# A change to a kernel

A Trainium2 kernel in raw Bass. Each change is traced through the code before it is run; then its result is given, and at the end why.

## The inputs

From the reference program:

~~~python
D_MODEL = 1024
BATCH = 1
SEQ = 256
DEPTH = 2
MOBA_HEADS = 8
HEAD_DIM = D_MODEL // MOBA_HEADS
ROT_DIM = HEAD_DIM // 4
ROPE_THETA = 500000.0
MOBA_BLOCK = 256
MOBA_TOPK = 3
MOBA_Q_CHUNK = 32
DSA_HEADS = 8
DSA_KV_HEADS = 2
DSA_TOPK_MAX = 256
DSA_Q_CHUNK = 128
IDX_HEADS = 8
IDX_DIM = 64
IDX_ROT_DIM = IDX_DIM // 4
D_FF = -(-8 * D_MODEL // (3 * 256)) * 256
MOBA_W = MOBA_HEADS * HEAD_DIM
DSA_QW = DSA_HEADS * HEAD_DIM
DSA_KVW = DSA_KV_HEADS * HEAD_DIM
IDX_QW = IDX_HEADS * IDX_DIM
IN_SIZES = (MOBA_W, MOBA_W, MOBA_W, DSA_QW, DSA_KVW, DSA_KVW, IDX_QW, IDX_DIM, IDX_HEADS, D_MODEL, D_MODEL)
N_IN = 3 * MOBA_W + DSA_QW + 2 * DSA_KVW + IDX_QW + IDX_DIM + IDX_HEADS + 2 * D_MODEL
N_MOD = 6
NORM_EPS = 1e-6
NEG_INF = -1e30
kernel_name = "hybrid_moba_dsa_gated_block"
_drawn_inputs = setup_inputs
def setup_inputs(seed: int = 0) -> dict:
    key = jax.random.key(seed)
    ks = jax.random.split(key, 16)
    f32 = jnp.float32
    x = jax.random.normal(ks[0], (BATCH, SEQ, D_MODEL), f32)
    c = jax.random.normal(ks[1], (BATCH, D_MODEL), f32)
    offset = jax.random.randint(ks[2], (BATCH, 1), 0, 4096, dtype=jnp.int32)
    positions = (offset + jnp.arange(SEQ, dtype=jnp.int32)[None, :]).astype(jnp.int32)
    def nrm(k, shape, fan_in):
        return jax.random.normal(k, shape, f32) * (fan_in ** -0.5)
    def gain(k):
        return 1.0 + 0.05 * jax.random.normal(k, (DEPTH, D_MODEL), f32)
    return {
        "x": x,
        "c": c,
        "positions": positions,
        "w_ada": nrm(ks[3], (DEPTH, D_MODEL, N_MOD * D_MODEL), D_MODEL),
        "b_ada": 0.01 * jax.random.normal(ks[4], (DEPTH, N_MOD * D_MODEL), f32),
        "g_pre_mix": gain(ks[5]),
        "g_post_mix": gain(ks[6]),
        "w_in": nrm(ks[7], (DEPTH, D_MODEL, N_IN), D_MODEL),
        "w_out": nrm(ks[8], (DEPTH, D_MODEL, D_MODEL), D_MODEL),
        "g_pre_ffn": gain(ks[9]),
        "g_post_ffn": gain(ks[10]),
        "w_gate": nrm(ks[11], (DEPTH, D_MODEL, D_FF), D_MODEL),
        "w_up": nrm(ks[12], (DEPTH, D_MODEL, D_FF), D_MODEL),
        "w_down": nrm(ks[13], (DEPTH, D_FF, D_MODEL), D_FF),
    }
def setup_inputs(seed=0):
    import zlib
    import numpy as np
    out = dict(_drawn_inputs(seed))
    spreads = {}
    factors = {}
    for name, (base, spread) in spreads.items():
        noise = np.random.default_rng([zlib.crc32(name.encode()), seed]).standard_normal(out[name].shape)
        drawn = base * np.exp(spread * noise) if base else spread * noise
        out[name] = __import__('jax').numpy.asarray(drawn.astype(out[name].dtype))
    for name, factor in factors.items():
        out[name] = (out[name] * factor).astype(out[name].dtype)
    return out
~~~

## The kernel

This version passes the check below. Parts that the changes do not touch are left out, as marked.

~~~python
from contextlib import ExitStack
import numpy as np
import concourse.bass as bass
from concourse import mybir
P = 128
D = 1024
SEQ = 256
DEPTH = 2
TT = SEQ // P
KT = D // P
DH = 128
HALF = DH // 4 // 2
IH, IDH = 8, 64
IHALF = IDH // 4 // 2
FF = 2816
N_TOP = SEQ // 4
THETA = 500000.0
EPS = 1e-6
NEG = -1e30
TAKEN = -3e38
SCALE = DH ** -0.5
KV_HEADS = 2
UNIT = 2048
SMALL = IDH + IH
HALF_QI = IH * IDH // 2
FIRST_COLS = (SMALL + HALF_QI, HALF_QI)
N_CHUNK = 15
FIRST_HEAD = 3
HEAD_CHUNKS = ([(False, h) for h in range(4)] + [(True, 0), (False, 4), (True, 2), (False, 5)]
               + [(True, 4), (False, 6), (True, 6), (False, 7)])
N_FF = FF // 256
OUT_UNIT = 1 + 2 * (N_CHUNK - 1)
FFN_UNIT = OUT_UNIT + KT // 2
UNITS = FFN_UNIT + 3 * N_FF
RAW, RING = 3, 5
PIECE = 1024
PARTS = 6
ADA_RING = 2
FIRST_RING = 3
FIRST_ORDER = ((0, False), (0, True), (1, False), (1, True), (2, False), (3, False), (2, True), (4, False),
               (5, False), (6, False), (3, True), (7, False), (4, True))
N_CONST = P + 3 * P + HALF
# ... lines 43 to 45 left out
ALU = mybir.AluOpType
ACT = mybir.ActivationFunctionType
SH1, SC1, GT1, SH2, SC2, GT2 = range(6)
def up_unit(j):
    return FFN_UNIT + (3 * j - 1 if j else 0)
def down_unit(j):
    return FFN_UNIT + (3 * j + 4 if j < N_FF - 1 else 3 * j + 2)
def chunk_units(l, c):
    if c > 1:
        return [2 * c - 1, 2 * c]
    return ([0, 2], [1])[c] if l == 0 else ([0, 1], [2])[c]
def unit_cols(l, u):
    return KT // 2 * FIRST_COLS[0] if u in chunk_units(l, 0) else UNIT
def two_pi_parts():
    rest, parts = 2 * np.pi, []
    for low in (9, 21, 33, 45):
        part = np.floor(rest * 2.0 ** low) / 2.0 ** low
        parts.append(float(part))
        rest -= part
    return parts
RSQRT_BITS = float(0x5F3759DF - 2 ** 22 - 2 ** 31)
NEWTON = 3
ROUND = 1.5 * 2.0 ** 23
PI_IN = 3.1415925
SPLITS = {2: [u + RING for u in (0, 1, 2)], 3: [u + RING for u in (3, 4)]} \
    | {s: [u + RING for u in chunk_units(0, s - 1)] for s in range(4, N_CHUNK + 1)} \
    | {N_CHUNK + 1: [OUT_UNIT + RING], N_CHUNK + 2: [OUT_UNIT + 1 + RING]}
MADE = [p for l in range(DEPTH) for p in (
    (l, GT1), (l, SC2), (l, SH2), (l, GT2), (l + 1, SC1), (l + 1, SH1))][:PARTS * DEPTH - 2]
MIX_PIECES = {1: (2, 0)} | {s: (1, 1) for s in (2, 3, 4)} | {s: (1, 0) for s in (5, 6, 7)} \
    | {s: (1, 1) for s in range(8, 14)} | {14: (1, 0)}
FIRST_PIECES = MIX_PIECES | {1: (0, 0), 9: (2, 1), 13: (2, 1)}
MIX_TABLES = ((8, 12), (5, 11))
def mix_pieces(l, s):
    return (MIX_PIECES if l else FIRST_PIECES).get(s, (0, 0))
TOP_STEPS = range(5, 5 + N_TOP // 16)
def ffn_pieces(l):
    if l + 1 < DEPTH:
        return (2, 3, 3, 2, 3, 2, 3, 2, 2, 2, 0), (4, 8)
    return (1, 1, 1, 1, 1, 1, 1, 1, 0, 0, 0), (9,)
def up_splits(j):
    ahead = [OUT_UNIT + 2 + RING, OUT_UNIT + 3 + RING] if j == 0 else [down_unit(j - 2) + RING] if j > 1 else []
    return ahead, [up_unit(j) + RING, up_unit(j) + 1 + RING]
FIRST_SPLIT = (0, 1, 3, 6)
FIRST_FILL = (30, 4, 4)
MIXER_FILL, FFN_FILL, TURN_FILL = 16, 23, 4
TURN_AT = 7
NORMS = [(-1, False, "x", t) for t in range(TT)] + [n for l in range(DEPTH) for n in (
    (l, mid, of, t) for mid in (True, False) for t in range(TT) for of in ("yx" if mid or l + 1 < DEPTH else "y"))]
OWN_NORMS = [n for n, (l, _, of, t) in enumerate(NORMS) if of == "x"]
POOL_NORMS = [n for n in range(len(NORMS)) if n not in OWN_NORMS]
def last_norm(n):
    return max((m for m in range(n) if NORMS[m][3] == NORMS[n][3]), default=None)
ATTENDED = [(dsa, h + b) for dsa, h in HEAD_CHUNKS for b in range(1 + dsa)]
HEADS = len(ATTENDED)
def hybrid_decoder_trunk(nc, x_in, c_in, pos_in, const_in, c_row, cols_in, ada_first, w_ada, b_ada, gains, w_stream, out):
    with ExitStack() as ctx:
        def sb(name, shape, dt=F32):
            return ctx.enter_context(nc.sbuf_tensor(name, shape, dt))
        def sem(name):
            return ctx.enter_context(nc.semaphore(name))
        ps = ctx.enter_context(nc.psum_tensor("ps", [P, 8, 512], F32))
        QKT, SCO, PTB, OUT = 4, 5, 6, 7
        sb("to_whole_kilobytes", [P, 224])
        raw = sb("raw", [P, RAW, UNIT])
        w_hi = sb("w_hi", [P, RING, UNIT], F32R)
        w_lo = sb("w_lo", [P, RING, UNIT], F32R)
        ada = sb("ada", [P, ADA_RING, PIECE])
        x = sb("x", [P, TT, D])
        t_hi = sb("t_hi", [P, KT, SEQ], F32R)
        t_lo = sb("t_lo", [P, KT, SEQ], F32R)
        m_hi = sb("m_hi", [P, 2, 2, SEQ], F32R)
        m_lo = sb("m_lo", [P, 2, 2, SEQ], F32R)
        mixed = sb("mixed", [P, TT, D])
        wide_t = sb("wide_t", [P, 4, D])
# ... lines 121 to 123 left out
        hbuf = pj[:, :, :, :].rearrange("p b t n -> p b (t n)")
        junk = hbuf[:, 2, :]
        kiw = sb("kiw", [P, TT, SMALL])
        kid = sb("kid", [P, TT, 2, IDH])
        kiT = sb("kiT", [P, SEQ])
        region = sb("region", [P, 4 * SEQ])
        c_rows = region[:, :]
        qiT = region[:, :].rearrange("p (b n) -> p b n", b=4)
        sx = region[:, 0:3 * P]
        prob = region[:, 3 * P:6 * P]
        qkT = sb("qkT", [P, 512])
        kbT = sb("kbT", [P, 512])
        vb = sb("vb", [P, TT, 256])
        relu = sb("relu", [P, 2, 3 * P])
        probT = relu[:, 0, :]
        ffn_s = relu[:, :, 0:256]
        score = sb("score", [P, 3 * P])
        keep = sb("keep", [P, 3 * P])
        ffn_m = sb("ffn_m", [P, TT, 256])
        rope_a, rope_b = ffn_m[:, 0, :], ffn_m[:, 1, :]
        const = sb("const", [P, N_CONST])
        ident = const[:, 0:P]
        causal = const[:, P:4 * P]
        inv_freq = const[:, 4 * P:4 * P + HALF]
        ones = sb("ones", [P, P])
        pos = sb("pos", [P, TT], I32)
        cT = sb("cT", [P, KT])
        cs = sb("cs", [P, KT])
        cols = sb("cols", [P, 3, KT])
        first_scale = sb("first_scale", [P, KT])
        first_shift = sb("first_shift", [P, 2, KT])
        posf = sb("posf", [P, TT])
        ang = sb("ang", [P, 7, TT, HALF])
        cos_t = sb("cos_t", [P, TT, 2 * HALF])
        sin_t = sb("sin_t", [P, TT, 2 * HALF])
        icos_t = sb("icos_t", [P, TT, 2 * IHALF])
        isin_t = sb("isin_t", [P, TT, 2 * IHALF])
        wis = sb("wis", [P, TT, IH])
        gtmp = kiT[:, :].rearrange("p (t n) -> p t n", t=TT)
        max8 = sb("max8", [P, 2, 8])
        ssq = sb("ssq", [P, TT])
        rstd = sb("rstd", [P, TT])
        rms = sb("rms", [P, TT, 2])
        nmax = sb("nmax", [P, 2, TT])
        rsum = sb("rsum", [P, 2, TT])
        rinv = sb("rinv", [P, TT])
        s_c = sem("c_landed")
        s_const = sem("const_landed")
        s_x = sem("x_landed")
        s_raw = [sem(f"raw_landed{i}") for i in range(RAW)]
        s_ada = [sem(f"ada_landed{i}") for i in range(ADA_RING)]
        s_bias = [sem(f"bias_landed{i}") for i in range(3)]
        s_cols = sem("columns_landed")
        s_first = [sem(f"first_block_landed{i}") for i in range(FIRST_RING)]
        s_gain = sem("gain_landed")
        s_out = sem("out_stored")
        s_zero = sem("sum_zeroed")
        s_shift = sem("shift_table")
# ... lines 182 to 202 left out
        s_ttr = sem("masked_min")
        s_gated = sem("head_gated")
        s_act_lo = sem("act_lo_split")
        s_h = sem("h_ready")
        s_xup = sem("x_updated")
        s_final = sem("half_result_ready")
        s_m = sem("m_ready")
        s_adause = sem("ada_used")
        s_table = sem("table_made")
        s_dve = sem("dve_chain")
        s_ones = sem("ones_set")
        s_mm = sem("projected")
        s_used = sem("unit_used")
        s_iT = sem("index_turned")
        s_qT = sem("qk_turned")
        s_logit = sem("index_logits")
        s_sco = sem("scores")
        s_prT = sem("prob_turned")
        s_av = sem("head_out")
        s_turn = sem("act_turned")
        s_y = sem("sublayer_out")
        s_up = sem("up_projected")
        s_c_row = sem("c_row_landed")
        s_c_rows = sem("silu_c_rows")
        s_mod = sem("first_scale_summed_and_x_turned")
        s_xn = sem("x_normed")
        s_first_sh = sem("first_shift_summed")
        s_first_cols = sem("first_scale_and_shift_ready")
        s_first_h = sem("first_h_made")
        s_first_hi = sem("first_hi_split")
        s_first_lo = sem("first_lo_split")
        N_MM, N_ROPE, N_QT, N_TURN, N_SPLIT = 2 * N_CHUNK, N_CHUNK, N_CHUNK - 2, 12 + 2 * N_FF, 12 + 2 * N_FF
        first_at = (mixed[:, :, :].rearrange("p t n -> p (t n)"),
                    wide_t[:, 0:2, :].rearrange("p t n -> p (t n)"), wide_t[:, 2:4, :].rearrange("p t n -> p (t n)"))
        def piece_at(n):
            return ada[:, n % ADA_RING, :], s_ada[n % ADA_RING], 16 * (n // ADA_RING + 1)
        def mm_no(c, t):
            return 2 * t + c + 1 if c < 2 else 2 * c + t + 1
        def turn_no(kind, i):
            return {"h1": -4, "mix": 0, "h2": 4, "m": 8}[kind] + i + 1
        def is_head(c):
            return FIRST_HEAD <= c < N_CHUNK
        def is_pair(c):
            return is_head(c) and HEAD_CHUNKS[c - FIRST_HEAD][0]
        def vhead(c, b=0):
            dsa, h = HEAD_CHUNKS[c - FIRST_HEAD]
            return ATTENDED.index((dsa, h + b))
        def last_head(c):
            return vhead(c, 1 if is_pair(c) else 0)
        used_units = [[chunk_units(l, c)[0] for c in range(N_CHUNK) if c != 1] + [OUT_UNIT + i for i in range(KT // 2 - 1)]
                      + sorted([up_unit(j) for j in range(N_FF)] + [down_unit(j) for j in range(N_FF - 1)])
                      for l in range(DEPTH)]
        N_USED = len(used_units[0])
        def inverse_rms(engine, link, t, done):
            u, y, e = rms[:, t, 0:1], rstd[:, t:t + 1], rms[:, t, 1:2]
            link(engine.tensor_scalar(u, ssq[:, t:t + 1], EPS, 0.5, ALU.add, ALU.mult))
            link(engine.tensor_scalar(y.bitcast(I32), u.bitcast(I32), -0.5, RSQRT_BITS, ALU.mult, ALU.add))
            for step in range(NEWTON):
                link(engine.tensor_scalar(e, y, u, y, ALU.mult, ALU.mult))
                ins = engine.tensor_scalar(y, e, 1.5, y, ALU.subtract, ALU.mult)
                if step < NEWTON - 1:
                    link(ins)
            ins.then_inc(done, 1)
        def wait_rstd(eng, n):
            if n in OWN_NORMS:
                eng.wait_ge(s_own_rstd, OWN_NORMS.index(n) + 1)
            else:
                eng.wait_ge(s_rstd, POOL_NORMS.index(n) + 1)
        def wait_multiplied(eng, U):
# ... lines 272 to 281 left out
            else:
                j = [up_unit(j) + 1 for j in range(N_FF)].index(u)
                eng.wait_ge(s_up, 2 * (l * N_FF + j) + 2)
        block = ctx.enter_context(nc.Block())
        @block.sync
        def _(sp):
            pieces = [0]
            def load_unit(l, u):
                U = l * UNITS + u
                if U >= DEPTH * UNITS:
                    return
                if U >= RAW:
                    sp.wait_ge(s_lo, U - RAW + 1)
                n = unit_cols(U // UNITS, U % UNITS)
                sp.dma_start(raw[:, U % RAW, 0:n], w_stream[U // UNITS, U % UNITS, :, 0:n]).then_inc(s_raw[U % RAW], 16)
            def load_pieces(count):
                for _ in range(count):
                    n = pieces[0]
                    l, part = MADE[n // KT]
                    dst, landed, _ = piece_at(n)
                    if n >= ADA_RING:
                        sp.wait_ge(s_adause, n - ADA_RING + 1)
                    k = n % KT
                    sp.dma_start(dst, w_ada[l, k * P:(k + 1) * P, part * D:(part + 1) * D]).then_inc(landed, 16)
                    pieces[0] += 1
            sp.dma_start(cT[:], c_in).then_inc(s_c, 16)
            sp.dma_start(x[:, :, :], x_in).then_inc(s_x, 16)
            sp.dma_start(c_rows, c_row.broadcast_to([P, D])).then_inc(s_c_row, 16)
            sp.dma_start(const[:], const_in).then_inc(s_const, 16)
            sp.dma_start(pos[:], pos_in).then_inc(s_const, 16)
            sp.dma_start(cols[:, :, :], cols_in).then_inc(s_cols, 16)
            for i, is_unit in FIRST_ORDER:
                if is_unit:
                    load_unit(0, i)
                    continue
                if i >= FIRST_RING:
                    sp.wait_ge(s_mod, i - FIRST_RING + 1)
                    sp.wait_ge(s_first_sh, i - FIRST_RING + 1)
                sp.dma_start(first_at[i % FIRST_RING], ada_first[i, :, :]).then_inc(s_first[i % FIRST_RING], 16)
            for l in range(DEPTH):
                if l:
# ... lines 323 to 345 left out
            sp.wait_ge(s_out, 2 * 16 * TT)
        @block.gpsimd
        def _(pool):
            links = [0]
            def link(ins):
                ins.then_inc(s_pool, 1)
                links[0] += 1
                pool.wait_ge(s_pool, links[0])
            zeroed = [0]
            def seed(buf, l, part, landed):
                nc.gpsimd.memset(buf[:, :], 0.0).then_inc(s_zero, 1)
                zeroed[0] += 1
                pool.wait_ge(s_zero, zeroed[0])
                pool.dma_start(buf[0:1, :], b_ada[l:l + 1, part * D:(part + 1) * D]).then_inc(landed, 16)
            def reduce(n, i):
                pool.wait_ge(s_adause, KT * (n + 1))
                nc.gpsimd.partition_all_reduce(acc[:, :], tables[i][:, :], P, bass.bass_isa.ReduceOp.add).then_inc(s_reduced, 1)
                pool.wait_ge(s_reduced, n + 1)
            def finish(n, i, l, which):
                reduce(n, i)
                pool.dma_start(tables[i][:, :], gains[which, l:l + 1, :].broadcast_to([P, D])).then_inc(s_gain, 16)
            def finish_shift(n, done):
                reduce(n, 2)
                nc.gpsimd.tensor_copy(shift_t[:, :], acc[:, :]).then_inc(s_shift, 1)
                pool.wait_ge(s_shift, done)
            def wait_norm_used(n):
                l, mid, of, t = NORMS[n]
                if of == "y":
                    pool.wait_ge(s_xup, 4 * l + (0 if mid else 2) + t + 1)
                elif l >= 0:
                    pool.wait_ge(s_h, 8 * l + (0 if mid else 4) + 2 * t + 2)
            def norm(n):
                if n in OWN_NORMS:
                    return
                t = NORMS[n][3]
                pool.wait_ge(s_sq, n + 1)
                if n > 1:
                    wait_norm_used(last_norm(n))
                inverse_rms(nc.gpsimd, link, t, s_rstd)
# ... lines 385 to 446 left out
        def _(act):
            def split_hi(l, u):
                U = l * UNITS + u
                if U >= DEPTH * UNITS:
                    return
                n = unit_cols(U // UNITS, U % UNITS)
                act.wait_ge(s_raw[U % RAW], 16 * (U // RAW + 1))
                if U >= RING:
                    wait_multiplied(act, U - RING)
                nc.scalar.activation(w_hi[:, U % RING, 0:n], raw[:, U % RAW, 0:n], ACT.Copy).then_inc(s_hi, 1)
# ... lines 457 to 486 left out
            def softmax_exp(l, v):
                n = l * HEADS + v
                act.wait_ge(s_ttr, n + 1)
                if n:
                    act.wait_ge(s_prT, n)
                if n > 1:
                    act.wait_ge(s_gated, n - 1)
                nc.scalar.activation(prob[:, 0:P], sx[:, 0:P], ACT.Exp, bias=nmax[:, v % 2, 0:1], scale=-1.0,
                                     accum_out=rsum[:, v % 2, 0:1])
                nc.scalar.activation(prob[:, P:3 * P], sx[:, P:3 * P], ACT.Exp, bias=nmax[:, v % 2, 1:2], scale=-1.0,
                                     accum_out=rsum[:, v % 2, 1:2]).then_inc(s_exp, 1)
            def copy_probT(l, v):
                act.wait_ge(s_prT, l * HEADS + v + 1)
                if v:
                    act.wait_ge(s_av, l * HEADS + v)
                else:
                    act.wait_ge(s_iacc, 4 * l + 4)
                nc.scalar.activation(probT, ps[:, PTB, 0:3 * P], ACT.Copy).then_inc(s_pT, 1)
            def copy_qkT(l, c):
                act.wait_ge(s_qT, l * N_QT + c - 1)
                if c == 2:
                    nc.scalar.activation(kbT[:, :], ps[:, QKT, :], ACT.Copy).then_inc(s_qkT, 1)
                    return
                if c > FIRST_HEAD:
                    act.wait_ge(s_sco, l * HEADS + last_head(c - 1) + 1)
                nc.scalar.activation(qkT[:, :], ps[:, QKT, :], ACT.Copy).then_inc(s_qkT, 1)
            def copy_index(l):
                act.wait_ge(s_iT, l * 3 + 1)
                nc.scalar.activation(kiT[:, :], ps[:, OUT, 0:SEQ], ACT.Copy).then_inc(s_iqk, 1)
                for i, bank in enumerate((QKT, PTB)):
                    act.wait_ge(s_iT, l * 3 + 2 + i)
                    nc.scalar.activation(region[:, 512 * i:512 * i + 512], ps[:, bank, :], ACT.Copy).then_inc(s_iqk, 1)
            def rectify(l, i):
                act.wait_ge(s_logit, 4 * l + i + 1)
                if i:
                    act.wait_ge(s_iacc, 4 * l + i)
                for b, bank in enumerate((SCO, OUT)):
                    ins = nc.scalar.activation(relu[:, b, :], ps[:, bank, 0:3 * P], ACT.Relu, scale=float(IDH) ** -0.5)
                ins.then_inc(s_relu, 1)
            def act_hi(l, kind, i, dst, src):
                act.wait_ge(s_turn, l * N_TURN + turn_no(kind, i))
                nc.scalar.activation(dst, src, ACT.Copy).then_inc(s_act_hi, 1)
            def h_hi(l, kind, t):
                for i in range(2):
                    act_hi(l, kind, 2 * t + i, t_hi[:, 4 * i:4 * i + 4, t * P:(t + 1) * P],
                           ps[:, PTB + i, :].rearrange("p (k n) -> p k n", k=4))
            def mix_hi(l, i):
                act_hi(l, "mix", i, m_hi[:, i % 2, :, :], ps[:, QKT, :].rearrange("p (k n) -> p k n", k=2))
            def m_hi_split(l, j, t):
                if j > 1:
                    wait_multiplied(act, l * UNITS + down_unit(j - 2))
                act_hi(l, "m", 2 * j + t, m_hi[:, j % 2, :, t * P:(t + 1) * P],
                       ps[:, PTB + t, 0:256].rearrange("p (k n) -> p k n", k=2))
# ... lines 540 to 556 left out
            def border(l, mid):
                to, kind = (l, "h2") if mid else (l + 1, "h1")
                own = [n for n, norm in enumerate(NORMS) if norm[:2] == (l, mid)]
                for n in own:
                    if l >= 0 and NORMS[n][2:] == ("x", 1):
                        h_hi(to, kind, 0)
                    sum_squares(n)
                if l >= 0 and to < DEPTH:
                    h_hi(to, kind, 1)
            def first_hi(k):
                act.wait_ge(s_first_cols, k + 1)
                if k > 1:
                    act.wait_ge(s_first_lo, k - 1)
                nc.scalar.activation(ffn_m[:, k % 2, :], ps[:, QKT + k % 4, 0:SEQ], ACT.Identity,
                                     bias=first_shift[:, 1, k:k + 1], scale=first_scale[:, k:k + 1]).then_inc(s_first_h, 1)
                act.wait_ge(s_first_h, k + 1)
                nc.scalar.activation(t_hi[:, k, :], ffn_m[:, k % 2, :], ACT.Copy).then_inc(s_first_hi, 1)
            act.wait_ge(s_c, 16)
            nc.scalar.activation(cs[:, :], cT[:, :], ACT.Silu).then_inc(s_cs, 1)
            sum_squares(0)
            act.wait_ge(s_c_row, 16)
            nc.scalar.activation(c_rows, c_rows, ACT.Silu).then_inc(s_c_rows, 1)
            for k in range(KT):
                if k in FIRST_SPLIT:
# ... lines 581 to 586 left out
            for l in range(DEPTH):
# ... lines 588 to 624 left out
                for j in range(N_FF):
# ... lines 626 to 630 left out
                    for t in range(TT):
# ... lines 632 to 636 left out
                        if n:
                            act.wait_ge(s_m, 2 * n + t - 1)
                        nc.scalar.activation(ffn_s[:, t, :], ps[:, QKT + t, 0:256], ACT.Silu).then_inc(s_silu, 1)
                    m_hi_split(l, j, 0)
                    split_hi(l, behind[0])
# ... lines 642 to 644 left out
                border(l, False)
        @block.vector
        def _(dve):
            links = [0]
            def link(ins):
                ins.then_inc(s_dve, 1)
                links[0] += 1
                dve.wait_ge(s_dve, links[0])
            def split_lo(l, u):
                U = l * UNITS + u
                if U >= DEPTH * UNITS:
                    return
                n = unit_cols(U // UNITS, U % UNITS)
                dve.wait_ge(s_hi, U + 1)
                nc.vector.tensor_tensor(w_lo[:, U % RING, 0:n], raw[:, U % RAW, 0:n],
                                        w_hi[:, U % RING, 0:n].bitcast(F32), ALU.subtract).then_inc(s_lo, 1)
            pieces = [0]
            def add_pieces(many):
                for _ in range(many):
                    m = pieces[0]
                    k, part = m % KT, m // KT
                    buf = tables[part % 3]
                    if k == 0:
                        dve.wait_ge(s_bias[part % 3], 16 * (part // 3 + 1))
                    src, landed, count = piece_at(m)
                    dve.wait_ge(landed, count)
                    if m:
                        dve.wait_ge(s_adause, m)
                    nc.vector.scalar_tensor_tensor(out=buf[:, :], in0=src, scalar=cs[:, k:k + 1],
                                                   in1=buf[:, :], op0=ALU.mult, op1=ALU.add).then_inc(s_adause, 1)
                    pieces[0] += 1
            def first_rms():
                tiles = [(rms[:, t, 0:1], rstd[:, t:t + 1], rms[:, t, 1:2], ssq[:, t:t + 1]) for t in range(TT)]
                done = [0, 0]
                def linked(t, ins):
                    ins.then_inc(s_dve, 1)
                    links[0] += 1
                    done[t] = links[0]
                for t, (u, y, e, sq) in enumerate(tiles):
                    linked(t, nc.vector.tensor_scalar(u, sq, EPS, 0.5, ALU.add, ALU.mult))
                for t, (u, y, e, sq) in enumerate(tiles):
                    dve.wait_ge(s_dve, done[t])
                    linked(t, nc.vector.tensor_scalar(y.bitcast(I32), u.bitcast(I32), -0.5, RSQRT_BITS, ALU.mult, ALU.add))
                for step in range(NEWTON):
                    for t, (u, y, e, sq) in enumerate(tiles):
                        dve.wait_ge(s_dve, done[t])
                        linked(t, nc.vector.tensor_scalar(e, y, u, y, ALU.mult, ALU.mult))
                    for t, (u, y, e, sq) in enumerate(tiles):
                        dve.wait_ge(s_dve, done[t])
                        ins = nc.vector.tensor_scalar(y, e, 1.5, y, ALU.subtract, ALU.mult)
                        if step < NEWTON - 1:
                            linked(t, ins)
                        else:
                            ins.then_inc(s_own_rstd, 1)
            def first_h(k):
                block = first_at[k % FIRST_RING]
                dve.wait_ge(s_first[k % FIRST_RING], 16 * (k // FIRST_RING + 1))
                if k:
                    dve.wait_ge(s_first_sh, k)
                nc.vector.tensor_tensor_reduce(junk, block[:, D:], c_rows, 1.0, 0.0, ALU.mult, ALU.add,
                                               first_shift[:, 0, k:k + 1]).then_inc(s_first_sh, 1)
                dve.wait_ge(s_mod, k + 1)
                nc.vector.tensor_scalar(first_scale[:, k:k + 1], ps[:, QKT + k % 4, SEQ:SEQ + 1], cols[:, 1, k:k + 1],
                                        cols[:, 0, k:k + 1], ALU.add, ALU.mult)
                dve.wait_ge(s_first_sh, k + 1)
                nc.vector.tensor_tensor(first_shift[:, 1, k:k + 1], first_shift[:, 0, k:k + 1], cols[:, 2, k:k + 1],
                                        ALU.add).then_inc(s_first_cols, 1)
            def first_lo(k):
                dve.wait_ge(s_first_hi, k + 1)
                nc.vector.tensor_tensor(t_lo[:, k, :], ffn_m[:, k % 2, :], t_hi[:, k, :].bitcast(F32),
                                        ALU.subtract).then_inc(s_first_lo, 1)
            def make_table(n):
                table, extra = ((gate_t, 0.0), (scale_t, 1.0))[(n - 1) % 2]
                dve.wait_ge(s_gain, 16 * n)
                nc.vector.scalar_tensor_tensor(out=table[:, :], in0=acc[:, :], scalar=extra, in1=table[:, :],
                                               op0=ALU.add, op1=ALU.mult).then_inc(s_table, 1)
            def rotate(src, dst, heads, width, cos, sin, done):
                half = width // 2
                a = rope_a[:, 0:TT * heads * width].rearrange("p (t h w) -> p t h w", t=TT, h=heads)
                b = rope_b[:, 0:TT * heads * width].rearrange("p (t h w) -> p t h w", t=TT, h=heads)
                for t in range(TT):
                    cb = cos[:, t:t + 1, :].broadcast_to([P, heads, width])
                    sn = sin[:, t:t + 1, :].broadcast_to([P, heads, width])
                    nc.vector.tensor_tensor(a[:, t], src[:, t], cb, ALU.mult)
                    ins = nc.vector.tensor_tensor(b[:, t], src[:, t], sn, ALU.mult)
                link(ins)
                for t in range(TT):
                    x1, x2 = dst[t]
                    h = x1.shape[1]
                    a1 = a[:, t] if h == heads else a[:, t].broadcast_to([P, h, width])
                    b1 = b[:, t] if h == heads else b[:, t].broadcast_to([P, h, width])
                    nc.vector.tensor_tensor(x1, a1[:, :, 0:half], b1[:, :, half:], ALU.add)
                    ins = nc.vector.tensor_tensor(x2, a1[:, :, half:], b1[:, :, 0:half], ALU.add)
                ins.then_inc(s_roped, 1)
                dve.wait_ge(s_roped, done)
# ... lines 740 to 763 left out
            def mask_scores(l, v):
                n = l * HEADS + v
                dve.wait_ge(s_sco, n + 1)
                if n:
                    dve.wait_ge(s_exp, n)
                m = keep if ATTENDED[v][0] else causal
                for t, cols in enumerate((slice(0, P), slice(P, 3 * P))):
                    ins = nc.vector.tensor_tensor_reduce(sx[:, cols], ps[:, SCO, cols], m[:, cols], -SCALE, 3e38,
                                                         ALU.add, ALU.min, nmax[:, v % 2, t:t + 1])
                ins.then_inc(s_ttr, 1)
            def gate_head(l, c, b):
# ... lines 775 to 779 left out
                nc.vector.reciprocal(rinv[:, :], rsum[:, v % 2, :])
                link(nc.vector.tensor_scalar(gates, gates, 0.5, 0.5, ALU.mult, ALU.add))
                dve.wait_ge(s_av, l * HEADS + v + 1)
                cols = slice(h * DH, (h + 1) * DH)
# ... lines 784 to 788 left out
                if merge:
                    link(ins)
                    ins = nc.vector.tensor_tensor(mixed[:, :, cols], mixed[:, :, cols], gtmp, ALU.add)
                ins.then_inc(s_gated, 1)
                dve.wait_ge(s_gated, l * HEADS + v + 1)
            def add_index(l, i):
                dve.wait_ge(s_relu, 4 * l + i + 1)
                for b in range(2):
                    for t, cols in enumerate((slice(0, P), slice(P, 3 * P))):
                        first = i == 0 and b == 0
                        ins = nc.vector.scalar_tensor_tensor(
                            out=score[:, cols], in0=relu[:, b, cols], scalar=wis[:, t, 2 * i + b:2 * i + b + 1],
                            in1=causal[:, cols] if first else score[:, cols], op0=ALU.mult, op1=ALU.add)
                    if b == 0:
                        link(ins)
                ins.then_inc(s_iacc, 1)
                dve.wait_ge(s_iacc, 4 * l + i + 1)
            def take_top(last):
                for t, cols in enumerate((slice(0, P), slice(P, 3 * P))):
                    ins = nc.vector.max(max8[:, t, :], score[:, cols])
                link(ins)
                for t, cols in enumerate((slice(0, P), slice(P, 3 * P))):
                    ins = nc.vector.match_replace(score[:, cols], max8[:, t, :], score[:, cols], TAKEN)
                link(ins)
                if last:
                    link(nc.vector.tensor_scalar(keep[:, :], score[:, :], 0.5 * TAKEN, NEG, ALU.is_gt, ALU.mult))
                    link(nc.vector.tensor_tensor(keep[:, :], keep[:, :], causal, ALU.add))
            def act_lo(l, kind, i, dst, src, hi):
                dve.wait_ge(s_act_hi, l * N_SPLIT + turn_no(kind, i))
                nc.vector.tensor_tensor(dst, src, hi.bitcast(F32), ALU.subtract).then_inc(s_act_lo, 1)
            def h_lo(l, kind, t):
                for i in range(2):
                    at = (slice(None), slice(4 * i, 4 * i + 4), slice(t * P, (t + 1) * P))
                    act_lo(l, kind, 2 * t + i, t_lo[at], ps[:, PTB + i, :].rearrange("p (k n) -> p k n", k=4), t_hi[at])
            def mix_lo(l, i):
                at = (slice(None), i % 2, slice(None), slice(None))
                act_lo(l, "mix", i, m_lo[at], ps[:, QKT, :].rearrange("p (k n) -> p k n", k=2), m_hi[at])
            def m_lo_split(l, j, t):
                at = (slice(None), j % 2, slice(None), slice(t * P, (t + 1) * P))
                act_lo(l, "m", 2 * j + t, m_lo[at], ps[:, PTB + t, 0:256].rearrange("p (k n) -> p k n", k=2), m_hi[at])
            def scaled(t):
                nc.vector.tensor_tensor(hbuf[:, t, :], x[:, t, :], scale_t[:, :], ALU.mult).then_inc(s_dve, 1)
                links[0] += 1
                made[t] = links[0]
            def normed(l, mid, t):
# ... lines 834 to 839 left out
                for i in range(2):
                    cols = slice(512 * i, 512 * i + 512)
                    shift = shift_t[:, cols]
                    nc.vector.scalar_tensor_tensor(out=hbuf[:, t, cols], in0=hbuf[:, t, cols],
                                                   scalar=rstd[:, t:t + 1], in1=shift,
                                                   op0=ALU.mult, op1=ALU.add).then_inc(s_h, 1)
            def gated(l, mid, t):
                dve.wait_ge(s_sq, NORMS.index((l, mid, "y", t)) + 1)
                nc.vector.tensor_tensor(hbuf[:, t, :], ps[:, 2 * t:2 * t + 2, :].rearrange("p b n -> p (b n)"),
                                        gate_t[:, :], ALU.mult).then_inc(s_dve, 1)
                links[0] += 1
                made[t] = links[0]
            def added(l, mid, t):
                wait_rstd(dve, NORMS.index((l, mid, "y", t)))
                dve.wait_ge(s_dve, made[t])
                if not mid and l + 1 == DEPTH:
                    for i in range(2):
                        cols = slice(512 * i, 512 * i + 512)
                        nc.vector.scalar_tensor_tensor(out=x[:, t, cols], in0=hbuf[:, t, cols], scalar=rstd[:, t:t + 1],
                                                       in1=x[:, t, cols], op0=ALU.mult, op1=ALU.add).then_inc(s_final, 1)
                    return
                nc.vector.scalar_tensor_tensor(out=x[:, t, :], in0=hbuf[:, t, :], scalar=rstd[:, t:t + 1],
                                               in1=x[:, t, :], op0=ALU.mult, op1=ALU.add).then_inc(s_xup, 1)
                dve.wait_ge(s_xup, 4 * l + (0 if mid else 2) + t + 1)
            made = [0, 0]
# ... lines 865 to 976 left out
        def _(pe):
            def product(dst, hi, lo, w_h, w_l, first, last):
                nc.tensor.matmul(dst, hi, w_h, start=first, stop=False)
                nc.tensor.matmul(dst, hi, w_l, start=False, stop=False)
                return nc.tensor.matmul(dst, lo, w_h, start=False, stop=last)
            def project(l, c, t, between=None):
                units = chunk_units(l, c)
                cols = FIRST_COLS[c] if c < 2 else 512
                bank = (c % 2) + 2 * t
                if c < 2:
                    pe.wait_ge(s_xup, 4 * l - 1 + t)
# ... lines 988 to 992 left out
                for k in range(KT):
                    if c == 0 and k % 4 == 0:
                        pe.wait_ge(s_act_lo, l * N_SPLIT + turn_no("h1", 2 * t + k // 4))
                    U = l * UNITS + units[k // per]
                    if t == 0 and k % per == 0:
                        pe.wait_ge(s_lo, U + 1)
                    a = (k % per) * cols
                    ins = product(ps[:, bank, 0:cols], t_hi[:, k, t * P:(t + 1) * P], t_lo[:, k, t * P:(t + 1) * P],
                                  w_hi[:, U % RING, a:a + cols], w_lo[:, U % RING, a:a + cols], k == 0, k == KT - 1)
                    if t == 1 and k == per - 1 < KT - 1:
# ... lines 1003 to 1006 left out
            def down(l, u, t, hi, lo, first, last, between=None):
                U = l * UNITS + u
# ... lines 1009 to 1021 left out
            def turn(dst, blocks, signal):
                for i, blk in enumerate(blocks):
                    ins = nc.tensor.transpose(dst[:, i * P:(i + 1) * P], blk, ident)
                ins.then_inc(signal, 1)
            def turn_h(l, kind, t):
                for i in range(2):
                    pe.wait_ge(s_h, 8 * l - (4 if kind == "h1" else 0) + 2 * t + i + 1)
                    if t:
                        pe.wait_ge(s_act_lo, l * N_SPLIT + turn_no(kind, i))
                    turn(ps[:, PTB + i, :], [hbuf[:, t, (4 * i + k) * P:(4 * i + k + 1) * P] for k in range(4)], s_turn)
            def turn_index(l):
                pe.wait_ge(s_roped, l * N_ROPE + 2)
                turn(ps[:, OUT, :], [kid[:, t, :, :].rearrange("p a n -> p (a n)") for t in range(TT)], s_iT)
                for i, bank in enumerate((QKT, PTB)):
                    turn(ps[:, bank, :], [pj[:, 1, t, (2 * i + j) * P:(2 * i + j + 1) * P]
                                          for j in range(2) for t in range(TT)], s_iT)
            def turn_qk(l, c):
                pe.wait_ge(s_roped, l * N_ROPE + c + 1)
                if c == 2:
                    pe.wait_ge(s_iqk, 3 * l + 2)
                else:
                    pe.wait_ge(s_qkT, l * N_QT + c - 2)
                step = 2 if is_pair(c) else 1
                turn(ps[:, QKT, :], [pj[:, c % 3, t, step * j * P:(step * j + 1) * P]
                                     for j in range(2) for t in range(TT)], s_qT)
            def index_logits(l, i):
                pe.wait_ge(s_iqk, 3 * l + 3)
                if i:
                    pe.wait_ge(s_relu, 4 * l + i)
                for b, bank in enumerate((SCO, OUT)):
                    rows = slice(IDH * b, IDH * (b + 1))
                    for t in range(TT):
                        ins = nc.tensor.matmul(ps[:, bank, t * P:(2 * t + 1) * P],
                                               qiT[rows, i, t * P:(t + 1) * P], kiT[rows, 0:(t + 1) * P],
                                               start=True, stop=True)
                ins.then_inc(s_logit, 1)
            def scores(l, c, b):
# ... lines 1059 to 1064 left out
                else:
                    pe.wait_ge(s_ttr, n)
                q = qkT[:, 256 * b:256 * b + SEQ]
                kv = h // (8 // KV_HEADS)
                k = kbT[:, kv * SEQ:(kv + 1) * SEQ] if dsa else qkT[:, SEQ:]
                nc.tensor.matmul(ps[:, SCO, 0:P], q[:, 0:P], k[:, 0:P], start=True, stop=True)
                nc.tensor.matmul(ps[:, SCO, P:3 * P], q[:, P:SEQ], k, start=True, stop=True).then_inc(s_sco, 1)
            def turn_prob(l, v):
                n = l * HEADS + v
                pe.wait_ge(s_exp, n + 1)
                if v:
                    pe.wait_ge(s_pT, n)
                else:
                    pe.wait_ge(s_iqk, 3 * l + 3)
                turn(ps[:, PTB, :], [prob[:, i * P:(i + 1) * P] for i in range(3)], s_prT)
            def weigh_values(l, c, b):
                v = vhead(c, b)
                n = l * HEADS + v
                pe.wait_ge(s_pT, n + 1)
                if n:
                    pe.wait_ge(s_gated, n)
                dsa, h = ATTENDED[v]
                kv = h // (8 // KV_HEADS)
                val = vb[:, :, kv * DH:(kv + 1) * DH] if dsa else pj[:, c % 3, :, 256:384]
                nc.tensor.matmul(ps[:, OUT, 0:P], probT[:, 0:P], val[:, 0, :], start=True, stop=True)
                nc.tensor.matmul(ps[:, OUT, P:2 * P], probT[:, P:2 * P], val[:, 0, :], start=True, stop=False)
                nc.tensor.matmul(ps[:, OUT, P:2 * P], probT[:, 2 * P:3 * P], val[:, 1, :],
                                 start=False, stop=True).then_inc(s_av, 1)
            def fill(bank, stationary, moving, cols, count):
                for _ in range(count):
                    nc.tensor.matmul(ps[:, bank, 0:cols], stationary, moving, start=True, stop=True)
            def first_block(k):
                block, bank = first_at[k % FIRST_RING], QKT + k % 4
                pe.wait_ge(s_first[k % FIRST_RING], 16 * (k // FIRST_RING + 1))
                if k > 3:
                    pe.wait_ge(s_first_h, k - 3)
                for i in range(KT):
                    nc.tensor.matmul(ps[:, bank, SEQ:SEQ + 1], block[:, i * P:(i + 1) * P], cs[:, i:i + 1],
                                     start=i == 0, stop=i == KT - 1)
                if k == 0:
                    pe.wait_ge(s_xn, TT)
                turn(ps[:, bank, :], [hbuf[:, t, k * P:(k + 1) * P] for t in range(TT)], s_mod)
            def first_product(c, t, k):
                units = chunk_units(0, c)
                cols = FIRST_COLS[c]
                per = KT // len(units)
                u = units[k // per]
                pe.wait_ge(s_lo, u + 1)
                pe.wait_ge(s_first_lo, k + 1)
                a = (k % per) * cols
                ins = product(ps[:, c + 2 * t, 0:cols], t_hi[:, k, t * P:(t + 1) * P], t_lo[:, k, t * P:(t + 1) * P],
                              w_hi[:, u % RING, a:a + cols], w_lo[:, u % RING, a:a + cols], k == 0, k == KT - 1)
                if k == KT - 1:
                    ins.then_inc(s_mm, 1)
                elif t == 1 and k == per - 1:
                    ins.then_inc(s_used, 1)
            def first_products(k, chunks):
                for t in range(TT):
                    for c in chunks:
                        first_product(c, t, k)
            def first_phase():
                pe.wait_ge(s_ones, 1)
                fill(2, ones[:, :], ones[:, :], P, FIRST_FILL[0])
                pe.wait_ge(s_cs, 1)
                pe.wait_ge(s_const, 32)
                first_block(0)
# ... lines 1131 to 1142 left out
            def turn_mixed(l, i):
                pe.wait_ge(s_gated, l * HEADS + 1 + max(v for v, (_, h) in enumerate(ATTENDED) if h // 2 == i))
                if i < 2:
                    pe.wait_ge(s_qkT, l * N_QT + N_QT - 1 + i)
                if i:
                    pe.wait_ge(s_act_lo, l * N_SPLIT + turn_no("mix", i - 1))
                turn(ps[:, QKT, :],
                     [mixed[:, t, (2 * i + k) * P:(2 * i + k + 1) * P] for k in range(2) for t in range(TT)], s_turn)
            def out_unit(l, i, t, between=None):
                pe.wait_ge(s_act_lo, l * N_SPLIT + turn_no("mix", i))
                if i == 0:
                    pe.wait_ge(s_pj, l * N_MM + mm_no(N_CHUNK - 1, t))
                down(l, OUT_UNIT + i, t, m_hi[:, i % 2], m_lo[:, i % 2], i == 0, i == KT // 2 - 1, between)
            def up(l, j, t, between=None):
                if j:
                    pe.wait_ge(s_m, 2 * (l * N_FF + j - 1) + t + 1)
                for k in range(KT):
                    if j == 0 and k % 4 == 0:
                        pe.wait_ge(s_act_lo, l * N_SPLIT + turn_no("h2", 2 * t + k // 4))
                    U = l * UNITS + up_unit(j) + k // 4
                    if t == 0 and k % 4 == 0:
                        pe.wait_ge(s_lo, U + 1)
                    a = (k % 4) * 512
                    ins = product(ps[:, QKT + t, :], t_hi[:, k, t * P:(t + 1) * P], t_lo[:, k, t * P:(t + 1) * P],
                                  w_hi[:, U % RING, a:a + 512], w_lo[:, U % RING, a:a + 512], k == 0, k == KT - 1)
                    if t == 1 and k == 3:
# ... lines 1169 to 1172 left out
            def turn_m(l, j, t):
                pe.wait_ge(s_m, 2 * (l * N_FF + j) + t + 1)
                pe.wait_ge(s_act_lo, l * N_SPLIT + (turn_no("m", 2 * (j - 1) + t) if j else turn_no("h2", 2 + t)))
                turn(ps[:, PTB + t, :], [ffn_m[:, t, k * P:(k + 1) * P] for k in range(2)], s_turn)
            def down_chunk(l, j, t):
                pe.wait_ge(s_act_lo, l * N_SPLIT + turn_no("m", 2 * j + t))
                if j == 0:
                    pe.wait_ge(s_xup, 4 * l + 1 + t)
                down(l, down_unit(j), t, m_hi[:, j % 2], m_lo[:, j % 2], j == 0, j == N_FF - 1)
            first_phase()
            for l in range(DEPTH):
                if l:
                    fill(SCO, t_hi[:, 0, 0:P], t_hi[:, 0:2, :], 2 * SEQ, FFN_FILL)
                    turn_h(l, "h1", 0)
                    fill(SCO, m_hi[:, 0, 0, 0:P], m_hi[:, 0, :, :], 2 * SEQ, TURN_FILL)
                    project(l, 0, 0)
                    project(l, 1, 0, lambda: turn_h(l, "h1", 1))
# ... lines 1190 to 1228 left out
                out_unit(l, 3, 1)
                fill(SCO, t_hi[:, 0, 0:P], t_hi[:, 0:2, :], 2 * SEQ, MIXER_FILL)
                turn_h(l, "h2", 0)
                fill(SCO, m_hi[:, 0, 0, 0:P], m_hi[:, 0, :, :], 2 * SEQ, TURN_FILL)
                up(l, 0, 0, lambda: turn_h(l, "h2", 1))
                up(l, 0, 1)
# ... lines 1235 to 1248 left out
_INS = ("x_in", "c_in", "pos_in", "const_in", "c_row", "cols_in", "ada_first", "w_ada", "b_ada", "gains", "w_stream")
def laid_out(x, c, positions, w_ada, b_ada, g_pre_mix, g_post_mix, w_in, w_out, g_pre_ffn, g_post_ffn,
             w_gate, w_up, w_down):
    f = lambda a: np.asarray(a)
    w_in, w_out, w_gate, w_up, w_down = map(f, (w_in, w_out, w_gate, w_up, w_down))
    sizes = (D, D, D, D, KV_HEADS * DH, KV_HEADS * DH, IH * IDH, IDH, IH, D, D)
    qa, ka, va, qb, kb, vb, qi, ki, wi, ga, gb, end = np.concatenate([[0], np.cumsum(sizes)])
    head = lambda base, h: list(range(base + h * DH, base + (h + 1) * DH))
    chunks = [list(range(ki, wi + IH)) + list(range(qi, qi + HALF_QI)), list(range(qi + HALF_QI, qi + 2 * HALF_QI)),
              list(range(kb, kb + 512))]
    chunks += [head(qb, h) + head(gb, h) + head(qb, h + 1) + head(gb, h + 1) if dsa
               else head(qa, h) + head(ka, h) + head(va, h) + head(ga, h) for dsa, h in HEAD_CHUNKS]
    stream = np.zeros((DEPTH, UNITS, P, UNIT), np.float32)
    for l in range(DEPTH):
        def put(u, rows):
            k = rows.shape[0] // P
            flat = rows.reshape(k, P, -1).transpose(1, 0, 2).reshape(P, -1)
            stream[l, u, :, :flat.shape[1]] = flat
        for n in range(N_CHUNK):
            units = chunk_units(l, n)
            rows = D // len(units)
            for i, u in enumerate(units):
                put(u, w_in[l][i * rows:(i + 1) * rows, chunks[n]])
        for i in range(KT // 2):
            put(OUT_UNIT + i, w_out[l][256 * i:256 * i + 256])
        for j in range(N_FF):
            both = np.concatenate([w_gate[l][:, 256 * j:256 * j + 256], w_up[l][:, 256 * j:256 * j + 256]], axis=1)
            for i in range(2):
                put(up_unit(j) + i, both[i * 512:(i + 1) * 512])
            put(down_unit(j), w_down[l][256 * j:256 * j + 256])
    part = lambda a, i: f(a)[0][..., i * D:(i + 1) * D]
    column = lambda a: a.reshape(KT, P).T
    ada_first = np.concatenate([
        part(w_ada, SC1).reshape(KT, P, KT, P).transpose(2, 1, 0, 3).reshape(KT, P, D),
        part(w_ada, SH1).reshape(D, KT, P).transpose(1, 2, 0)], axis=2)
    const = np.zeros((P, N_CONST), np.float32)
    const[:, 0:P] = np.eye(P)
    past = np.arange(P)[None, :] <= np.arange(P)[:, None]
    const[:, P:2 * P] = np.where(past, 0.0, NEG)
    const[:, 3 * P:4 * P] = np.where(past, 0.0, NEG)
    const[:, 4 * P:] = (THETA ** (-np.arange(HALF) / HALF)).astype(np.float32)
    return {
        "x_in": f(x).reshape(TT, P, D).transpose(1, 0, 2),
        "c_in": f(c).reshape(KT, P).T,
        "pos_in": f(positions).reshape(TT, P).T,
        "const_in": const,
        "c_row": np.ascontiguousarray(f(c)).reshape(1, D),
        "cols_in": np.stack([column(f(g_pre_mix)[0]), column(part(b_ada, SC1)), column(part(b_ada, SH1))], axis=1),
        "ada_first": ada_first,
        "w_ada": f(w_ada),
        "b_ada": f(b_ada),
        "gains": np.stack([f(g_pre_mix), f(g_post_mix), f(g_pre_ffn), f(g_post_ffn)]),
        "w_stream": stream,
    }
def kernel(**inputs):
    import concourse.bacc as bacc
    from concourse.bass_utils import run_bass_kernel_spmd
    nc = bacc.Bacc("TRN2", target_bir_lowering=False, num_devices=1)
    arrays = {k: np.ascontiguousarray(v) for k, v in laid_out(**inputs).items()}
    args = [nc.dram_tensor(n, arrays[n].shape, mybir.dt.from_np(arrays[n].dtype), kind="ExternalInput").ap() for n in _INS]
    out = nc.dram_tensor("out", (TT, P, D), F32, kind="ExternalOutput").ap()
    hybrid_decoder_trunk(nc, *args, out)
    r = run_bass_kernel_spmd(nc, [arrays], core_ids=[0])
    return r.results[0]["out"].reshape(1, SEQ, D)
~~~

## The check

Each version is built for the chip and then run in the instruction-level simulator with its race detector on. The run must end, and the outputs must be finite and agree with the reference within bounds. A version can fail by a data race, a semaphore race, a deadlock, NaN or inf, wrong values, a read of memory that it has not written, or a refusal by the build. The simulator fills memory that was never written with NaN and refuses most reads of bytes that still belong to an earlier tile. The race detector takes semaphore waits and drains, with what follows from them, as order. Queue order serves between TensorE's matmuls and transposes, except in the row-tile case below; on another engine it does not order a compute instruction's write after an earlier compute instruction's read, whatever the distance. It also counts as data races, when nothing orders them, two engines on one PSUM bank and 32-partition quadrant, reads included; two matmuls from different row tiles of one tiling mode into one bank and quadrant; and two Pool instructions in which different Q7 cores both read or both write the same 16 partitions, the cores being counted from each operand's start partition. A wait on an engine's compute instruction covers its earlier compute instructions. Most reads of SBUF or PSUM bytes last written under another tensor's name are refused, padding included.

## Change 1, to the kernel above

~~~diff
--- before.py
+++ after.py
@@ -87,6 +87,7 @@
     ahead = [OUT_UNIT + 2 + RING, OUT_UNIT + 3 + RING] if j == 0 else [down_unit(j - 2) + RING] if j > 1 else []
     return ahead, [up_unit(j) + RING, up_unit(j) + 1 + RING]
 FIRST_SPLIT = (0, 1, 3, 6)
+ON_PE = 5
 FIRST_FILL = (30, 4, 4)
 MIXER_FILL, FFN_FILL, TURN_FILL = 16, 23, 4
 TURN_AT = 7
@@ -151,7 +152,7 @@
         cs = sb("cs", [P, KT])
         cols = sb("cols", [P, 3, KT])
         first_scale = sb("first_scale", [P, KT])
-        first_shift = sb("first_shift", [P, 2, KT])
+        first_shift = sb("first_shift", [P, 3, KT])
         posf = sb("posf", [P, TT])
         ang = sb("ang", [P, 7, TT, HALF])
         cos_t = sb("cos_t", [P, TT, 2 * HALF])
@@ -227,6 +228,7 @@
         s_mod = sem("first_scale_summed_and_x_turned")
         s_xn = sem("x_normed")
         s_first_sh = sem("first_shift_summed")
+        s_first_sc = sem("first_scale_summed_on_dve")
         s_first_cols = sem("first_scale_and_shift_ready")
         s_first_h = sem("first_h_made")
         s_first_hi = sem("first_hi_split")
@@ -701,10 +703,15 @@
                 dve.wait_ge(s_first[k % FIRST_RING], 16 * (k // FIRST_RING + 1))
                 if k:
                     dve.wait_ge(s_first_sh, k)
+                if k >= ON_PE:
+                    nc.vector.tensor_tensor_reduce(junk, block[:, 0:D], c_rows, 1.0, 0.0, ALU.mult, ALU.add,
+                                                   first_shift[:, 2, k:k + 1]).then_inc(s_first_sc, 1)
+                    dve.wait_ge(s_first_sc, k - ON_PE + 1)
                 nc.vector.tensor_tensor_reduce(junk, block[:, D:], c_rows, 1.0, 0.0, ALU.mult, ALU.add,
                                                first_shift[:, 0, k:k + 1]).then_inc(s_first_sh, 1)
                 dve.wait_ge(s_mod, k + 1)
-                nc.vector.tensor_scalar(first_scale[:, k:k + 1], ps[:, QKT + k % 4, SEQ:SEQ + 1], cols[:, 1, k:k + 1],
+                scale_sum = ps[:, QKT + k % 4, SEQ:SEQ + 1] if k < ON_PE else first_shift[:, 2, k:k + 1]
+                nc.vector.tensor_scalar(first_scale[:, k:k + 1], scale_sum, cols[:, 1, k:k + 1],
                                         cols[:, 0, k:k + 1], ALU.add, ALU.mult)
                 dve.wait_ge(s_first_sh, k + 1)
                 nc.vector.tensor_tensor(first_shift[:, 1, k:k + 1], first_shift[:, 0, k:k + 1], cols[:, 2, k:k + 1],
@@ -1095,12 +1102,13 @@
                     nc.tensor.matmul(ps[:, bank, 0:cols], stationary, moving, start=True, stop=True)
             def first_block(k):
                 block, bank = first_at[k % FIRST_RING], QKT + k % 4
-                pe.wait_ge(s_first[k % FIRST_RING], 16 * (k // FIRST_RING + 1))
                 if k > 3:
                     pe.wait_ge(s_first_h, k - 3)
-                for i in range(KT):
-                    nc.tensor.matmul(ps[:, bank, SEQ:SEQ + 1], block[:, i * P:(i + 1) * P], cs[:, i:i + 1],
-                                     start=i == 0, stop=i == KT - 1)
+                if k < ON_PE:
+                    pe.wait_ge(s_first[k % FIRST_RING], 16 * (k // FIRST_RING + 1))
+                    for i in range(KT):
+                        nc.tensor.matmul(ps[:, bank, SEQ:SEQ + 1], block[:, i * P:(i + 1) * P], cs[:, i:i + 1],
+                                         start=i == 0, stop=i == KT - 1)
                 if k == 0:
                     pe.wait_ge(s_xn, TT)
                 turn(ps[:, bank, :], [hbuf[:, t, k * P:(k + 1) * P] for t in range(TT)], s_mod)
@@ -1279,7 +1287,8 @@
     part = lambda a, i: f(a)[0][..., i * D:(i + 1) * D]
     column = lambda a: a.reshape(KT, P).T
     ada_first = np.concatenate([
-        part(w_ada, SC1).reshape(KT, P, KT, P).transpose(2, 1, 0, 3).reshape(KT, P, D),
+        np.concatenate([part(w_ada, SC1).reshape(KT, P, KT, P).transpose(2, 1, 0, 3).reshape(KT, P, D)[:ON_PE],
+                        part(w_ada, SC1).reshape(D, KT, P).transpose(1, 2, 0)[ON_PE:]], axis=0),
         part(w_ada, SH1).reshape(D, KT, P).transpose(1, 2, 0)], axis=2)
     const = np.zeros((P, N_CONST), np.float32)
     const[:, 0:P] = np.eye(P)
~~~

### Trace

**Step 1. The diff, hunk by hunk.**
- `ON_PE = 5` is a new constant.
- `first_shift` grows from [P, 2, KT] to [P, 3, KT], from 64 to 96 bytes per partition.
- `s_first_sc` is a new semaphore.
- In the Vector `first_h(k)`, k >= 5 gains a `tensor_tensor_reduce` over `block[:, 0:D]` and `c_rows` into `junk` and `first_shift[:, 2, k]`, with a wait.
- In the same function, the scale operand comes from PSUM for k < 5 and from `first_shift[:, 2, k]` for k >= 5.
- In the TensorE `first_block(k)`, the wait on `s_first` and the eight one-column matmuls are kept only for k < 5.
- In `laid_out`, the first half of `ada_first` takes the shift's layout for rows 5 to 7.

**Step 2. Do the host layout and the arithmetic agree?** The first piece is sliced `[:5]`, giving (5, 128, 1024). The second is (3, 128, 1024). Joined on axis 0 they give (8, 128, 1024), and with the shift half (8, 128, 2048), as before. For k >= 5 the entry [k, p, d] is `w[d, k*128+p]`. The reduce multiplies it by `c_rows`, which holds silu(c[d]) on every partition, and sums over d. That is the scale for column k*128+p. For k < 5, TensorE contracts d in eight blocks with `cs[:, i]`, and those rows keep the old layout. Both sides cut at 5, and the later `(sum + cols[:, 1]) * cols[:, 0]` is unchanged. The values agree up to fp32 summation order.

**Step 3. Are the new operands legal?** The added reduce has the same form as the shift's: two fp32 SBUF inputs starting at partition 0, with an accumulator output of [P, 1]. `tensor_scalar` now reads an SBUF [P, 1] tensor with two SBUF pointer scalars, all starting at partition 0, so no quadrants differ. Slice 2 of `first_shift` exists after the resize, and the reduce writes column k before it is read.

**Step 4. Neighbours on Vector, k = 5.** The order is: wait `s_first[2]` >= 32, wait `s_first_sh` >= 5, new reduce, wait `s_first_sc` >= 1, shift reduce, wait `s_mod` >= 6, `tensor_scalar`, wait `s_first_sh` >= 6, add.
- The write of `junk` by k = 4's shift reduce is complete by `s_first_sh` >= 5.
- The second write of `junk` follows `dve.wait_ge(s_first_sc, k - ON_PE + 1)`.
- `tensor_scalar` reads `first_shift[:, 2, 5]` after that same wait.

The Trainium skill's VectorE page warns that the DRAIN does not make a same-engine read after a write safe; here a semaphore does it. At k = 7 the wait is for 3, the third increment. `s_first_sc` has one incrementing engine, which waits each time, so no count can be met by another increment.

**Step 5. Does the scale half get overwritten while Vector reads it?** SP loads block i after `s_mod` >= i-2 and `s_first_sh` >= i-2. Load 5 needs 3 of each, load 6 needs 4, load 7 needs 5. The last block displaced is 4, still read by TensorE, and `s_mod` = 5 follows its matmuls. Blocks 5, 6 and 7 are displaced by no further load, as KT is 8. The weaker meaning of `s_mod` 6 to 8 therefore harms no ring load.

**Step 6. Later users of the same bytes.** Block 5 lies in `wide_t[:, 2:4]`, block 6 in `mixed` and block 7 in `wide_t[:, 0:2]`. The tables may use `wide_t`; their definitions (121 to 123) and the Pool sequence that first seeds them (385 to 446) are left out. A wait on `s_first_sh` >= 8 covers the new read, because the new reduce precedes that increment on Vector. For blocks 6 and 7 a wait on `s_mod` alone would cover neither the landing nor the new read of `block[:, 0:D]`. A seed of a shift half already needs Vector's signal; whether one of a scale half waits for it is not visible. This stays an open risk, not a finding.

**Step 7. The removed TensorE wait.** Without `s_first`, the only wait left in `first_block` ahead of the turn for k = 5 is `s_first_h` >= 2. Its inputs are `hbuf` tiles 0 and 1, waited for at k = 0 by `s_xn` >= 2, while `junk` is tile 2. Its bank is 5, last used by k = 1. ScalarE's read there is finished by `s_first_h` = 2, and Vector's read of column 256 preceded `s_first_cols` = 2, which that ScalarE instruction awaited. At k = 6 and 7 the banks are 6 and 7 with `s_first_h` >= 3 and 4. So the early turn meets no other engine in its bank. Column 256 is not read for k >= 5. ScalarE reads columns 0:256 after `s_first_cols` >= k+1, itself behind Vector's `s_mod` >= k+1.

**Step 8. Semaphore counts and progress.** `s_first[2]` is awaited at 16 by both engines for block 2. SP issues load 5 only after both have passed, so 32 cannot mix with 16. For blocks 5 to 7 Vector is the printed waiter. Progress: TensorE waits for less, and the added Vector wait concerns an instruction Vector just issued. Load 7 needs counts of 5, reached from blocks 0 to 4. There is no new cycle. Part of `first_phase` is left out, but it calls the same function in its old order.

**Step 9. `c_rows` at the new read.** It aliases `region`, rewritten by `copy_index`. That follows projections built on `s_first_lo`, hence after every `first_h`. At the start, the shift reduce at k = 0 already reads `c_rows`, ahead of k = 5; the wait on `s_c_rows` itself is in left-out lines.

**Step 10. Space.** The large tensors from the pad to `wide_t`: 896 + 24576 + 40960 + 40960 + 8192 + 8192 + 16384 + 8192 + 8192 + 16384 = 172928 bytes. `pj`, as [P, 3, 2, 512] by its uses, adds 12288. The printed rest, from `kiw` to `rinv`, is 25816. The sum is 211032, against about 212992 usable. Adding 32 leaves 1928; even 32-byte rounding of the eight smallest tensors takes only about 170. Left-out lines could add a small tensor, but 32 bytes are unlikely to decide. One more semaphore fits within the 256 on the core, of which some are reserved.

**Step 11. Weighing.** No printed line yields a fault. The riskiest new access is Vector's read of `block[:, 0:D]` for blocks 5 to 7; no further ring load displaces those blocks, and any later user waiting on `s_first_sh` at 8 is ordered too. The residue is a data race if an unseen Pool seed over block 7 relies on `s_mod` alone. The forecast is a pass.

Verdict before the run: it passes the check (chance of passing: 77 in 100).

### Result

The version passed the check. It also gave the right result on a Trainium2 chip.

## Why change 1 passed

A near version failed with a data race:

~~~text
RaceCondition: Single-core race (core 0)
WRITE(first_shift) without proper synchronization with prior op READ(first_shift) which is DVE instruction #55, but this WRITE is only synchronized with DVE instructions through #54.
[cut]
~~~

From that version to this one:

~~~diff
--- before.py
+++ after.py
@@ -153,5 +153,5 @@
         cols = sb("cols", [P, 3, KT])
         first_scale = sb("first_scale", [P, KT])
-        first_shift = sb("first_shift", [P, 2, KT])
+        first_shift = sb("first_shift", [P, 3, KT])
         posf = sb("posf", [P, TT])
         ang = sb("ang", [P, 7, TT, HALF])
@@ -706,10 +706,10 @@
                 if k >= ON_PE:
                     nc.vector.tensor_tensor_reduce(junk, block[:, 0:D], c_rows, 1.0, 0.0, ALU.mult, ALU.add,
-                                                   first_shift[:, 1, k:k + 1]).then_inc(s_first_sc, 1)
+                                                   first_shift[:, 2, k:k + 1]).then_inc(s_first_sc, 1)
                     dve.wait_ge(s_first_sc, k - ON_PE + 1)
                 nc.vector.tensor_tensor_reduce(junk, block[:, D:], c_rows, 1.0, 0.0, ALU.mult, ALU.add,
                                                first_shift[:, 0, k:k + 1]).then_inc(s_first_sh, 1)
                 dve.wait_ge(s_mod, k + 1)
-                scale_sum = ps[:, QKT + k % 4, SEQ:SEQ + 1] if k < ON_PE else first_shift[:, 1, k:k + 1]
+                scale_sum = ps[:, QKT + k % 4, SEQ:SEQ + 1] if k < ON_PE else first_shift[:, 2, k:k + 1]
                 nc.vector.tensor_scalar(first_scale[:, k:k + 1], scale_sum, cols[:, 1, k:k + 1],
                                         cols[:, 0, k:k + 1], ALU.add, ALU.mult)
~~~

For k >= 5 the weak spot is the pair after `dve.wait_ge(s_mod, k + 1)`. `tensor_scalar` reads the scale sum and carries no increment. The next Vector instruction writes `first_shift[:, 1, k:k + 1]`. The only wait between them, `dve.wait_ge(s_first_sh, k + 1)`, covers the shift reduce, which is issued before `tensor_scalar`, not the read itself.

In the near version the scale sum also lay in `first_shift[:, 1, k:k + 1]`, so the final add overwrote the bytes that `tensor_scalar` had just read. The message fits: a WRITE of `first_shift` against an earlier READ that is DVE instruction #55, synchronised only through #54. Likely #55 is `tensor_scalar` and #54 the shift reduce.

The rule comes from the check's text, and the message applies it: outside TensorE, queue order does not order a compute instruction's write after an earlier compute instruction's read.

Here the reduce writes and `tensor_scalar` reads `first_shift[:, 2, k:k + 1]`, in the tensor enlarged to `[P, 3, KT]`. The unordered pair remains but shares no bytes. In the kernel before the change, `tensor_scalar` read PSUM instead, so the same add was harmless. Whether the near version would go wrong on a chip is not run.

The trace in hindsight. Steps 3 and 4 come nearest to deciding the case: they close the read after the reduce through `s_first_sc`. They never test the final add's write of `first_shift` against `tensor_scalar`'s unsignalled read, which is what the third slice keeps apart, so the pass was forecast without its main reason.

The recounts hold: 64 to 96 bytes, load 7 needing 5, `s_first[2]` at 32, and 211032 bytes of the counted tensors. The result settles, for this build, the doubts over a Pool seed of `wide_t` (step 6), the `c_rows` wait (step 9) and space (step 10). All three rested partly on left-out lines, as did the `first_phase` order in step 8.

To carry over. When a Vector operand moves into a small scratch tensor, check the next Vector write to that tensor: if the only wait between covers an instruction older than the read, the two must not share bytes.
